# A change to a kernel

A Trainium2 kernel in raw Bass. Each change is traced through the code before it is run; then its result is given, and at the end why.

## The inputs

From the reference program:

~~~python
D_MODEL = 1024
BATCH = 1
SEQ = 1024
DEPTH = 1
CONV_CH = D_MODEL // 2
CONV_WIDTH = 31
N_HEADS = 8
HEAD_DIM = 64
ATTN_WIDTH = N_HEADS * HEAD_DIM
D_FF = ((8 * D_MODEL // 3 + 255) // 256) * 256
Q_BLOCK = 128
EPS = 1e-6
COL_SIZES = (2 * CONV_CH,
             ATTN_WIDTH,
             ATTN_WIDTH,
             ATTN_WIDTH,
             N_HEADS,
             D_MODEL,
             D_MODEL)
IN_COLS = sum(COL_SIZES)
COL_SPLITS = tuple(int(s) for s in np.cumsum(COL_SIZES)[:-1])
CTX_LEN = 256
GRID_W = 64
ATTN_HEADS = 4
ATTN_HEAD_DIM = 64
ATTN_V_DIM = 2 * ATTN_HEAD_DIM
ATTN_QK_W = ATTN_HEADS * 2 * ATTN_HEAD_DIM
ATTN_V_W = ATTN_HEADS * ATTN_V_DIM
CONV_W = 512
CONV_K = 3
MIX_W = ATTN_V_W + CONV_W
PROJ_W = 2 * ATTN_QK_W + ATTN_V_W + 3 * CONV_W
ROPE_BASE = 10000.0
ROT_AXIS = ATTN_HEAD_DIM // 2
N_EXPERTS = 16
CAP_FACTOR = 2
D_EXPERT = 1024
_drawn_inputs = setup_inputs
def setup_inputs(seed=0):
    out = dict(first_inputs(seed))
    for name, value in second_inputs(seed + 1).items():
        if name != "x":
            out[name + "_2"] = value
    return out
def setup_inputs(seed=0):
    import zlib
    import numpy as np
    out = dict(_drawn_inputs(seed))
    spreads = {}
    factors = {'g_conv_ln': 3.253,
     'b_conv_ln': 3.644,
     'g_q': 5.788,
     'g_k': 4.73,
     'norm_post_ffn_2': 4.774,
     'lambda_q1_2': 3.608,
     'lambda_q2_2': 8.0,
     'lambda_k2_2': 8.0,
     'subln_g_2': 5.965}
    for name, (base, spread) in spreads.items():
        noise = np.random.default_rng([zlib.crc32(name.encode()), seed]).standard_normal(out[name].shape)
        drawn = base * np.exp(spread * noise) if base else spread * noise
        out[name] = __import__('jax').numpy.asarray(drawn.astype(out[name].dtype))
    for name, factor in factors.items():
        out[name] = (out[name] * factor).astype(out[name].dtype)
    return out
~~~

## The kernel

This version passes the check below. Parts that the changes do not touch are left out, as marked.

~~~python
from contextlib import ExitStack
import numpy as np
import concourse.bass as bass
from concourse import mybir
ALU = mybir.AluOpType
ACT = mybir.ActivationFunctionType
F32 = mybir.dt.float32
F32R = mybir.dt.float32r
U32 = mybir.dt.uint32
AX = mybir.AxisListType
P = 128
S = 1024
D = 1024
NT = S // P
# ... lines 15 to 20 left out
MISC = 1720
HALVES = (slice(0, 512), slice(512, 1024))
SHARED = (
    (("cols_T", 2), ("pj_mm", 32)),
    (("n1_T", 16), ("cum_mm", 1), ("qk_T", 32), ("ga_mm", 16), ("gb_mm", 16), ("n2_T", 16), ("ffu_mm", 4),
     ("a2_qk1", 32), ("sl_mm", 1)),
    (("glu_mm", 16), ("fg_mm", 2), ("fg_T", 1), ("pj_half", 32)),
    (("at_pTa", 64), ("ada_mm", 12), ("a2_pv", 32), ("mc_T", 1), ("xm_T", 8), ("ex_mm", 192)),
    (("at_pv", 64), ("ya_mm", 16), ("res_k", 3), ("md_T", 1), ("cx_T", 8), ("kc_mm", 4), ("n3_T", 16),
     ("a2_qk0", 32)),
    (("at_oT", 32), ("ln_sum", 2), ("ln_var", 2), ("yc_mm", 16), ("res_mm", 52), ("vc_mm", 4), ("qk2_mm", 16),
     ("v2_mm", 16), ("cv2_mm", 24), ("a2_pT", 96), ("rt_mm", 8), ("aff_T", 4), ("top_T", 1), ("AB_mm", 1),
     ("xs_T", 32), ("last_up", 1)),
    (("at_pTd", 32), ("ffg_mm", 4), ("a2_oT", 32), ("o2_mm", 8), ("hi_T", 32)),
    (("round", 2), ("n1_sq", 8), ("pj_v", 32), ("a2_val", 32), ("hi_hi", 32)),
    (("w_hi", 143), ("a2_exp1", 32)),
    (("n1_hi", 16), ("glu_sig", 8), ("cf", 1), ("fgT", 2), ("fg_a", 2), ("pj_sq", 32), ("a2_sq", 32), ("xm_a", 8),
     ("aff_exp", 2), ("h7_a", 1), ("e_hi", 192)),
    (("qk_ev", 32), ("a2_p", 96), ("ys", 30), ("n5_sq", 8), ("last_sq", 1)),
    (("at_exp", 64), ("ga", 16), ("gb", 16), ("ms_hi", 8), ("res_sq", 40), ("n3_hi", 16), ("c2_u", 8),
     ("a2_exp0", 32)),
    (("at_pta", 64), ("cn_hi", 8), ("n2_hi", 16), ("ffg", 4), ("vc", 4), ("qk2", 16), ("v2", 16), ("sk_hi", 24),
     ("o_hi", 8), ("o2_sq", 8), ("ex_silu", 32)),
    (("at_ot", 32), ("ln_sq", 8), ("ln_root", 2), ("os_hi", 4), ("cn", 8), ("n2_hat_a", 1),
     ("xc_sq", 2), ("cx_hi", 8), ("kc", 4), ("n3_a", 8), ("lm_exp", 1), ("mc_hi", 4)),
    (("mx_hi", 32), ("n4_sq", 8), ("xst_hi", 32)),
    (("n1_ms", 8), ("pj_nrm", 32), ("mx_lo", 32), ("o2_norm", 8)),
# ... lines 48 to 54 stand in the diff
     ("c2_m", 8), ("a2_max1", 32), ("n4_hat", 14)),
    (("at_rec", 64), ("ms_lo", 8), ("res", 52), ("subg", 1), ("lm", 5), ("a2_mix", 32), ("o2", 8), ("aff0", 5),
     ("tk_ix", 16), ("gT", 1), ("e_lo", 188), ("n5_hat", 8)),
    (("at_om", 64), ("ln_mid", 8), ("ln_rec", 2), ("mg_z", 16), ("n2_ms", 2), ("row_one", 2), ("mdr", 1),
     ("xc_ms", 2), ("md", 3), ("cx_lo", 8), ("rp", 8), ("mod_row", 3), ("sk_lo", 24), ("o_lo", 8), ("o2_ms", 8)),
    (("at_ptd", 32), ("ln_mul", 8), ("os_lo", 4), ("cn_lo", 8), ("mg_y", 16), ("n2_hat", 2), ("ffm", 4),
     ("xc_hat", 2), ("cx", 8), ("c2_o", 8), ("mc_lo", 4), ("sl", 1), ("lgs", 8), ("aff7", 5), ("tk", 32), ("ixf", 1),
     ("AB", 1), ("pick", 5), ("iT", 1), ("xst", 32), ("last_sum", 2), ("last_ms", 1), ("last_hat", 1),
     ("last_row", 1)),
    (("consts", 6), ("n1_inv", 8), ("zero", 1), ("qk_ones", 4), ("pj_inv", 32), ("a2_om", 32), ("anti", 2),
     ("o2_inv", 8), ("last_inv", 1)),
    (("pj_aug", 32), ("n2_inv", 2), ("xc_inv", 2), ("n3_inv", 2), ("a2_po", 64), ("n4_inv", 8), ("h7_p", 2),
     ("e_lp", 4), ("n5_inv", 8)),
)
def program(nc, a, out):
    with ExitStack() as ctx:
        Kernel(nc, ctx, a, out).emit()
class Stream:
    def __init__(self, name, raw, size):
        self.name, self.raw, self.size = name, raw, size
        self.items, self.done, self.slot, self.before, self.landed = [], [], [], [], []
        self.per_raw, self.made_hi, self.made_lo = [0] * len(raw), 0, 0
    def add(self, pieces, done):
        r = len(self.items) % len(self.raw)
        self.per_raw[r] += 16 * len(pieces)
        self.landed.append(self.per_raw[r])
        self.items.append(pieces)
# ... lines 82 to 92 left out
class Kernel:
# ... lines 94 to 101 left out
    def sem(self, name, count=None):
        chain = self.chain.get(name, ((name, 0),))
        first = chain[0][0]
        if first not in self.sems:
            self.sems[first] = self.ctx.enter_context(self.nc.semaphore(first))
        if count is None:
            return self.sems[first]
        before = [n for n, _ in chain].index(name)
        return self.sems[first], sum(c for _, c in chain[:before]) + count
# ... lines 111 to 119 left out
    def f(self, kb, *shape):
        return self.view(F32, kb, shape)
# ... lines 122 to 131 left out
    def memory(self):
        nc, a, m, f = self.nc, self.a, self.m, self.f
        self.base = base = (nc.sbuf_base + 31) // 32 * 32
        self.misc = nc.alloc_sbuf_tensor_at("misc", [P, MISC], F32, offset=base + 201 * 1024)
        self.ident_r, self.mask_r = [nc.alloc_sbuf_tensor_at(f"round{j}", [P, P], F32R, offset=base + 201 * 1024 + j * P * 4)
                                     for j in (0, 3)]
        self.ident = self.ident_r[:, 0:P].bitcast(F32)
        self.ps = self.ctx.enter_context(nc.psum_tensor("ps", [P, 8, 512], F32))
        dram = lambda n, *shape: nc.dram_tensor(n, shape, F32, kind="Internal").ap()
        self.xh_dram, self.ff_dram = dram("xhat_scratch", S, D), dram("ff_scratch", S, D)
        self.x3_dram, self.mod_dram = dram("x3_scratch", S, D), dram("mod_scratch", 2, 6 * D)
        self.x1_dram, self.hid_dram = dram("x1_scratch", S, D), dram("hid_scratch", 7 * FF // 2, 512)
        self.ffo_dram = dram("ffo_scratch", FF // 2, 2048)
        self.rows_dram = dram("rows_scratch", 4, D)
        self.x_in = a["x"].rearrange("o s d -> (o s) d")
        self.out_rows = self.out.rearrange("o s d -> (o s) d")
        self.eye, self.ones, self.tri, self.mask, self.nhalf = m(P), m(P), m(P), m(P), m(64)
        self.colsA, self.colsB, self.bfb, self.gqk = m(56), m(124), m(8), m(2)
        self.ss3, self.ss, self.inv = m(8, 3), m(8), m(8)
        self.cf = m(8, 2)
        self.two_eyes = m(8)
        o = self.mpos
        self.row_parts = [self.misc[:, o + j * P:o + (j + 1) * P] for j in range(2)] + [self.tri, self.mask]
        self.zf, self.zb, self.lf = m(64), m(64), m(64)
        self.Lp, self.cc, self.ncc = m(8, 8), m(8, 8), m(8, 8)
        self.rows_a, self.rows_b, self.crow = f(104, P), f(104.5, P), f(105, P)
        self.where, row = {}, 0
        for name, n in (("g_mix", 8), ("g_ffn", 8), ("norm_pre_mix_2", 8), ("norm_pre_ffn_2", 8), ("b_dw", 4),
                        ("g_conv_ln", 4), ("b_conv_ln", 4), ("conv_w", 12)):
# ... lines 161 to 167 stand in the diff
        self.SQ = [f(86.0625 + j, 256) for j in range(2)]
        self.OM = [f(88.0625, P), m(P)]
        self.PB = [f(89 + 4 * j, 1024) for j in range(2)]
        self.PT = [f(97 + 4 * j, 8, P) for j in range(2)]
        self.OT = f(105, 4, 1024)
        self.st4, self.iv4 = [m(4), m(4)], [m(4), m(4)]
        self.nmax, self.rsum, self.rinv = [m(1), m(1)], [m(1), m(1)], [m(1), m(1)]
        self.GA, self.rs = f(64, 8, 1024), f(96, 1024)
        self.CNh = [self.r((100, 193, 197, 165)[ct], 1024) for ct in range(4)]
        self.CNl = [self.r(137 + 4 * ct, 1024) for ct in range(4)]
        self.OTh, self.OTl = self.r(121, 4, 1024), self.r(105, 4, 1024)
        self.sg = [f(96 + 2 * j, 512) for j in range(2)]
        self.X, self.MS = f(105, 8, 1024), self.pair(0, 32, 8, 1024)
        self.jk = [[f(145 + 2 * j, 512) for j in range(2)], 2 * [f(165, 512)]]
        self.H2 = self.pair(0, 32, 8, 1024)
        self.first_tiles = [f(o, 512) for o in (140, 142, 145, 147)]
        self.second_tiles = [f(o, 512) for o in (149, 151)]
        self.out_raw = [f(o, 2048) for o in (137, 145, 193)]
        self.bq = [[f(96 + 8 * k + 2 * j, 512) for j in range(4)] for k in range(4)]
        piece = lambda k, j: self.r(96 + 8 * k + 2 * j, 512)
        self.TT = {"T1": [self.pair(64 + 2 * k, 72 + 2 * k, 512) for k in range(4)],
                   "T2": [self.pair(80 + 2 * k, 88 + 2 * k, 512) for k in range(4)],
                   "T3": [(piece(k, 0), piece(k, 1)) for k in range(4)],
                   "T4": [(piece(k, 2), piece(k, 3)) for k in range(4)]}
        self.snap1, self.snap16, self.snap165 = f(128, 512), [f(130, 512), f(132, 512)], f(134, 512)
        self.S1 = [f(136, 512), f(138, 512)]
        self.fraw = [[f(32 + 4 * k + 2, 512) for k in range(4)], [f(4 * k + 2, 512) for k in range(4)]]
# ... lines 195 to 244 left out
    def col(self, name, i):
        return self.colsA[:, self.where[name] + i:self.where[name] + i + 1]
# ... lines 247 to 254 left out
        for mt in range(4):
# ... lines 256 to 265 left out
        for mt in range(8):
# ... lines 267 to 269 left out
        for mt in range(8):
# ... lines 271 to 293 left out
        for mt in range(4):
# ... lines 295 to 306 left out
        for ct in range(4):
# ... lines 308 to 426 left out
        sp, a, sem = self.sp, self.a, self.sem
# ... lines 428 to 444 left out
        pool, sem = self.pool, self.sem
# ... lines 446 to 471 left out
    def pool_sums_load(self, m, j):
        n = self.SUM_SETS[j].index(m)
        if n:
            self.pool.wait_ge(*self.sem(f"t_out{j}", 16 * n))
# ... lines 476 to 478 left out
    def pool_sums_make(self, m, j):
        pool, sem = self.pool, self.sem
# ... lines 481 to 489 left out
        pool.dma_start(self.ffo_dram[m * P:(m + 1) * P, :], self.out_raw[j]).then_inc(sem(f"t_out{j}"), 16)
# ... lines 491 to 502 left out
    def act_rows(self):
        act, a, sem = self.act, self.a, self.sem
        vec = lambda v: v.rearrange("o (c p) -> (o c) p", p=P)
        for name in ("g_mix", "g_ffn", "norm_pre_mix_2", "norm_pre_ffn_2", "b_dw", "g_conv_ln", "b_conv_ln"):
# ... lines 507 to 511 left out
    def act_front(self):
        act, sem = self.act, self.sem
# ... lines 514 to 519 left out
        def high(n):
            half, f = n // 8, n % 8
            act.wait_ge(*sem("n1_T", n + 1))
            act.activation(self.HT[0][:, f, HALVES[half]], self.ps[:, self.n1_bank(n), :], ACT.Copy,
                           scale=self.col("g_mix", f)).then_inc(sem("n1_hi"), 1)
# ... lines 525 to 531 left out
        act.wait_ge(*sem("cols", 1))
# ... lines 533 to 540 left out
    def dve_front(self):
        dve, sem, ps = self.dve, self.sem, self.ps
# ... lines 543 to 548 left out
        def low(n):
            half, f = n // 8, n % 8
            dve.wait_ge(*sem("n1_hi", n + 1))
            dve.scalar_tensor_tensor(
                out=self.HT[1][:, f, HALVES[half]], in0=ps[:, self.n1_bank(n), :], scalar=self.col("g_mix", f),
                in1=self.HT[0][:, f, HALVES[half]].bitcast(F32), op0=ALU.mult, op1=ALU.subtract).then_inc(
                sem("n1_lo"), 1)
# ... lines 556 to 558 left out
        dve.tensor_copy(self.colsA, ps[:, 7, 0:56]).then_inc(sem("cols"), 1)
        dve.wait_ge(*sem("cols", 1))
# ... lines 561 to 578 left out
    def pe_front(self):
        pe, sem, ps, ident = self.pe, self.sem, self.ps, self.ident
# ... lines 581 to 588 left out
        for i in range(4):
            pe.wait_ge(*sem("n1_hat", i + 1))
            if i == 0:
                pe.wait_ge(*sem("cols", 1))
# ... lines 593 to 598 left out
    def pe_turn_rest(self):
        pe, sem = self.pe, self.sem
        for f in range(8):
            if f >= 6:
                pe.wait_ge(*sem("n1_lo", f + 3))
# ... lines 604 to 608 left out
    def pe_glu(self):
        pe, sem = self.pe, self.sem
        for mt in range(4):
            for part in range(2):
                (w,) = self.operand(self.ws, 2 * mt + part)
                for hf in range(2):
                    n = 4 * mt + 2 * part + hf
                    if n == 7:
                        pe.wait_ge(*sem("cols", 3))
                    elif n < 8:
                        pe.wait_ge(*sem("n1_lo", (1, 9)[n] if n < 2 else 16))
                    elif part == 0:
                        pe.wait_ge(*sem("glu_sig", 2 * (mt - 2) + hf + 1))
                    else:
                        pe.wait_ge(*sem("glu", 2 * (mt - 2) + hf + 1))
                    for k in range(8):
                        if n < 2:
                            pe.wait_ge(*sem("n1_lo", 8 * n + k + 1))
# ... lines 627 to 633 left out
    def pe_turn_taps(self):
        pe, sem, ps, ident = self.pe, self.sem, self.ps, self.ident
        pe.wait_ge(*sem("n1_lo", 16))
# ... lines 637 to 639 left out
    def act_glu(self):
        for mt in range(4):
            self.high(self.ws, 2 * mt + 3)
            for hf in range(2):
                n = 4 * mt + hf
                self.act.wait_ge(*self.sem("glu_mm", n + 1))
                self.act.activation(self.CA[:, mt, HALVES[hf]], self.ps[:, n % 8, :], ACT.Sigmoid).then_inc(
                    self.sem("glu_sig"), 1)
            self.high(self.ws, 2 * mt + 4)
    def dve_glu(self):
        for mt in range(4):
            self.low(self.ws, 2 * mt + 4)
            if mt == 1:
                self.dve.wait_ge(*self.sem("cols_T", 2))
                self.dve.tensor_copy(self.colsB, self.ps[:, 7, 64:188]).then_inc(self.sem("cols"), 1)
                self.dve.tensor_copy(self.cf.rearrange("p k r -> p r k"),
                                     self.ps[:, 7, 192:208].rearrange("p (r k) -> p r k", r=2)).then_inc(
                    self.sem("cols"), 1)
            for hf in range(2):
                n = 4 * mt + 2 + hf
                c = self.CA[:, mt, HALVES[hf]]
                self.dve.wait_ge(*self.sem("glu_sig", 2 * mt + 2))
                self.dve.wait_ge(*self.sem("glu_mm", n + 1))
                self.dve.tensor_tensor(c, self.ps[:, n % 8, :], c, ALU.mult).then_inc(self.sem("glu"), 1)
    def pe_forget(self):
        pe, sem, ps = self.pe, self.sem, self.ps
# ... lines 666 to 673 left out
    def pe_turn_forget(self):
        pe, sem, ps = self.pe, self.sem, self.ps
        pe.wait_ge(*sem("glu", 5))
        pe.wait_ge(*sem("fgT", 2))
        pe.wait_ge(*sem("fg_two", 1))
# ... lines 679 to 681 left out
    def act_forget(self):
        act, sem = self.act, self.sem
        act.wait_ge(*sem("cols", 3))
# ... lines 685 to 688 left out
            act.copy(self.fgT[0:16, HALVES[hf]], self.ps[0:16, hf, :]).then_inc(sem("fgT"), 1)
        self.high(self.ws, self.i_pj + 6)
        act.wait_ge(*sem("fg_d", 3))
        act.activation(self.zb, self.zb, ACT.Exp, scale=-1.0).then_inc(sem("fg_a"), 1)
        act.wait_ge(*sem("fg_a", 1))
        act.activation(self.zb, self.zb, ACT.Ln, bias=1.0).then_inc(sem("fg_a"), 1)
    def dve_forget(self):
        dve, sem = self.dve, self.sem
        dve.wait_ge(*sem("round", 1))
        dve.tensor_tensor(self.two_eyes[0:16, :], self.ident[0:16, 0:8], self.ident[0:16, 8:16], ALU.add).then_inc(
            sem("fg_two"), 1)
        self.low(self.ws, self.i_pj + 6)
        dve.wait_ge(*sem("fg_T", 1))
        by8 = lambda x: x.rearrange("p (a b) -> p a b", a=8)
        dve.tensor_tensor(by8(self.zf), by8(self.ps[:, 2, 0:64]),
                          self.bfb.rearrange("p (o b) -> p o b", o=1).to_broadcast([P, 8, 8]), ALU.add).then_inc(
            sem("fg_d"), 1)
        dve.wait_ge(*sem("fg_d", 1))
        dve.tensor_scalar(self.zb, self.zf, -1.0, None, ALU.mult).then_inc(sem("fg_d"), 1)
        dve.wait_ge(*sem("fg_d", 2))
        dve.tensor_tensor(self.zb, self.zb, self.zf, ALU.max).then_inc(sem("fg_d"), 1)
        dve.wait_ge(*sem("fg_a", 2))
        dve.scalar_tensor_tensor(out=self.lf, in0=self.zf, scalar=0.0, in1=self.zb, op0=ALU.min,
                                 op1=ALU.subtract).then_inc(sem("fg_d"), 1)
        for i in range(1, 8):
            dve.wait_ge(*sem("fg_d", 3 + i))
            dve.tensor_tensor(self.Lp[:, i, :], self.Lp[:, i - 1, :], self.lf[:, (i - 1) * 8:i * 8],
# ... lines 716 to 723 stand in the diff
                dve.wait_ge(*sem("cols", 3))
                for j in range(2):
                    dve.wait_ge(*sem(f"t_out{j}", 64))
# ... lines 727 to 737 stand in the diff
            self.pool.memset(self.QK[j][:, 0:2, 64:65], 1.0).then_inc(self.sem("qk_ones"), 1)
            self.pool.memset(self.QK[j][:, 2:4, 65:66], 1.0).then_inc(self.sem("qk_ones"), 1)
    def pe_cumulate(self):
        pe, sem, ps = self.pe, self.sem, self.ps
        pe.wait_ge(*sem("fg_d", 11))
        pe.wait_ge(*sem("glu", 7))
        self.mm(ps[:, 6, 0:64], self.ones, self.Lp.rearrange("p a b -> p (a b)"), True, False)
        self.mm(ps[:, 6, 0:64], self.tri, self.lf, False, True).then_inc(sem("cum_mm"), 1)
    def dve_cumulate(self):
        dve, sem = self.dve, self.sem
        dve.wait_ge(*sem("cum_mm", 1))
        dve.tensor_copy(self.cc.rearrange("p a b -> p (a b)"), self.ps[:, 6, 0:64]).then_inc(sem("cc"), 1)
        dve.tensor_scalar(self.ncc.rearrange("p a b -> p (a b)"), self.ps[:, 6, 0:64], -1.0, None,
                          ALU.mult).then_inc(sem("cc"), 1)
    UNITS = [(i, h) for i in range(NT) for h in range(2)]
    def wide_before(self, g, u):
        return 8 * g + max(0, u - 8)
    def tile_bank(self, t):
        return (5, 7)[t % 2]
    def scores_of(self, u):
        b0, kw = 2 * (u % 2), (self.UNITS[u][0] + 1) * P
        return b0, self.ps[:, b0:b0 + 1 + (kw > 512), :].rearrange("p a b -> p (a b)")[:, 0:kw]
    def unit(self, s, back):
        n = s - 4 - back
        return (n // 16, n % 16) if 0 <= n < 64 else (None, None)
    def tile(self, s, back):
# ... lines 764 to 773 left out
            self.pe_dense(s, 0)
            g, u = self.unit(s, 0)
            if g is not None:
                self.pe_scores(g, u)
            if s == 0:
                self.pe_turn_forget()
            g, u = self.unit(s, 2)
            if g is not None:
                self.pe_values(g, u)
            g, u = self.unit(s, 1)
            if g is not None:
                self.pe_turn_p(g, u, 0)
            self.pe_dense(s, 1)
            if s == 1:
                self.pe_cumulate()
            if g is not None and u >= 8:
                self.pe_turn_p(g, u, 1)
    def pe_dense(self, s, part):
        quarter = 2 * (s % 2) + part
        if s < 64:
            self.pe_project(s // 16, s % 16 // 2, quarter)
        elif s < 70:
            self.pe_gate_tile((s - 64) // 2, quarter)
    def act_attention(self):
        for s in range(71):
            if s == 64:
                self.high(self.ws, self.i_ga + 2)
# ... lines 801 to 806 stand in the diff
            g, t = self.tile(s, 2)
            if g is not None:
                self.act_squares(g, t)
            g, t = self.tile(s, 3)
            if g is not None:
                self.act_turn_qk(g, t)
            g, u = self.unit(s, 3)
            if g is not None and u % 2:
                self.act_copy_o(g, u)
            g, u = self.unit(s, 0)
            if g is not None:
                self.act_exp(g, u)
            g, u = self.unit(s, 1)
            if g is not None:
                self.act_copy_p(g, u)
            g, t = self.tile(s, 2)
            if g is not None:
                self.act_values(g, t)
# ... lines 825 to 831 stand in the diff
                self.dve_cumulate()
            if s == 64:
                self.low(self.ws, self.i_ga + 2)
            elif s and s % 16 == 15:
                self.low(self.ws, min(self.i_pj + 6 * (s // 16 + 1) + 3, self.i_ga + 1))
            elif s and s % 16 == 0:
                self.low(self.ws, self.i_pj + 6 * (s // 16 + 1))
            tg, t = self.tile(s, 2)
            if tg is not None:
                self.dve_mean_squares(tg, t)
            g, u = self.unit(s, 0)
            if g is not None:
                self.dve_largest(g, u)
            g, u = self.unit(s, 1)
            if g is not None:
                self.dve_inverse_sum(g, u)
            g, u = self.unit(s, 2)
            if g is not None:
                self.dve_scale(g, u)
            if tg is not None:
                self.dve_normed(tg, t)
            taps = self.TAPS[s % 16] if 4 <= s < 64 else 2 * (s % 16 > 0)
            if taps == 3:
                self.dve_taps(1)
            g, u = self.unit(s, 1)
            if g is not None and u >= 8:
                self.dve_copy_p(g, u)
            self.dve_taps(min(taps, 2))
    def pe_project(self, g, t, quarter):
        pe, sem, ps = self.pe, self.sem, self.ps
# ... lines 862 to 866 left out
        elif quarter == 0:
            pe.wait_ge(*sem(("glu_sig", "glu")[t], 8))
# ... lines 869 to 877 left out
        act, sem = self.act, self.sem
# ... lines 879 to 891 left out
        dve, sem = self.dve, self.sem
# ... lines 893 to 899 left out
        dve.tensor_scalar(self.st4[j], self.st4[j], 1.0 / 64, EPS, ALU.mult, ALU.add).then_inc(sem("pj_ms"), 1)
    def dve_normed(self, g, t):
        dve, sem = self.dve, self.sem
        pq, pk, _ = self.segments(g, t)
        n, j = 8 * g + t, t % 2
        dve.wait_ge(*sem("pj_inv", n + 1))
        if n >= 2:
            dve.wait_ge(*sem("qk_T", n - 1))
        for q, src in ((0, pq), (1, pk)):
            m = dve.tensor_tensor(
                self.QK[j][:, 2 * q:2 * q + 2, 0:64], src.rearrange("p (h d) -> p h d", h=2),
                self.iv4[j][:, 2 * q:2 * q + 2].rearrange("p (h o) -> p h o", o=1).to_broadcast([P, 2, 64]), ALU.mult)
        m.then_inc(sem("pj_nrm"), 1)
    def pool_project(self):
        pool, sem = self.pool, self.sem
        for n in range(4 * NT):
            g, t = n // NT, n % NT
            j = t % 2
            pool.wait_ge(*sem("pj_ms", n + 1))
            if n >= 2:
                pool.wait_ge(*sem("pj_nrm", n - 1))
            pool.tensor_tensor(self.iv4[j], self.st4[j], self.nhalf[:, 0:4], ALU.pow).then_inc(sem("pj_inv"), 1)
            if n == 0:
                pool.wait_ge(*sem("cc", 2))
                pool.wait_ge(*sem("qk_ones", 4))
            if n >= 2:
                pool.wait_ge(*sem("qk_T", n - 1))
# ... lines 927 to 932 stand in the diff
        pe.wait_ge(*sem("pj_aug", 8 * g + t + 1))
        pe.wait_ge(*sem("pj_nrm", 8 * g + t + 1))
        for q in range(4):
            m = pe.transpose(ps[0:66, self.tile_bank(t), q * P:(q + 1) * P], self.QK[t % 2][:, q, :], self.ident)
        m.then_inc(sem("qk_T"), 1)
    def act_turn_qk(self, g, t):
        act, sem = self.act, self.sem
        v = self.ps[0:66, self.tile_bank(t), :].rearrange("p (q n) -> p q n", q=4)
        sl = slice(t * P, (t + 1) * P)
        act.wait_ge(*sem("qk_T", 8 * g + t + 1))
        if g:
            act.wait_ge(*sem("at_qk", 16 * g))
        act.activation(self.QT[0:66, :, sl], v[:, 0:2, :], ACT.Copy, scale=self.gqk[0:66, 0:1])
        act.activation(self.KT[0:66, :, sl], v[:, 2:4, :], ACT.Copy, scale=self.gqk[0:66, 1:2]).then_inc(
            sem("qk_ev"), 1)
    def pe_scores(self, g, u):
        pe, sem = self.pe, self.sem
        i, h = self.UNITS[u]
        kw = (i + 1) * P
        b0, _ = self.scores_of(u)
        pe.wait_ge(*sem("qk_ev", 8 * g + i + 1))
        if g or u >= 2:
            pe.wait_ge(*sem("at_exp", 16 * g + u - 1))
        else:
            pe.wait_ge(*sem("fg_d", 1))
            pe.wait_ge(*sem("glu", 6))
        for c0 in range(0, kw, 512):
# ... lines 960 to 967 left out
        dve, sem = self.dve, self.sem
# ... lines 969 to 974 left out
        act, sem = self.act, self.sem
# ... lines 976 to 984 left out
        pe, sem, ps = self.pe, self.sem, self.ps
# ... lines 986 to 1000 left out
        act, sem = self.act, self.sem
# ... lines 1002 to 1007 left out
        dve, sem, j = self.dve, self.sem, u % 2
# ... lines 1009 to 1014 left out
        dve, sem, j = self.dve, self.sem, u % 2
# ... lines 1016 to 1020 left out
        pe, sem = self.pe, self.sem
# ... lines 1022 to 1035 left out
        dve, sem = self.dve, self.sem
# ... lines 1037 to 1044 left out
        pe, sem = self.pe, self.sem
# ... lines 1046 to 1051 left out
        act, sem, i = self.act, self.sem, self.UNITS[u][0]
# ... lines 1053 to 1060 left out
        pe, sem = self.pe, self.sem
        mt, hf = n // 2, n % 2
# ... lines 1063 to 1077 left out
        mt, hf = n // 2, n % 2
# ... lines 1079 to 1082 left out
    def pe_gate_a(self):
        pe, sem, ps = self.pe, self.sem, self.ps
        for mt in range(8):
# ... lines 1086 to 1089 left out
            if mt == 3:
                pe.wait_ge(*sem("ln_add", 3))
# ... lines 1092 to 1094 left out
                for hf in range(2):
                    self.mm(ps[:, 4 + hf, :], self.ones, self.CA[:, 0, HALVES[hf]], True, True).then_inc(sem("ln_sum"), 1)
            if mt == 5:
                pe.wait_ge(*sem("ln_add", 6))
                for hf in range(2):
                    self.mm(ps[:, 4 + hf, :], self.ones, self.CA[:, 0, HALVES[hf]], True, True).then_inc(sem("ln_var"), 1)
    def act_gate_a(self):
        act, sem, ps = self.act, self.sem, self.ps
        act.wait_ge(*sem("at_pv", 64))
        for mt in range(8):
# ... lines 1105 to 1108 left out
            if mt == 3:
                for n in range(8):
                    hf, ct = n // 4, n % 4
                    act.wait_ge(*sem("ln_mid", n + 1))
                    act.activation(self.CA[:, ct, HALVES[hf]], self.CO[:, ct, HALVES[hf]], ACT.Square).then_inc(
                        sem("ln_sq"), 1)
            if mt == 5:
                for hf in range(2):
                    r = self.rs[:, HALVES[hf]]
                    act.wait_ge(*sem("ln_ms", hf + 1))
                    act.activation(r, r, ACT.Sqrt).then_inc(sem("ln_root"), 1)
            if mt == 6:
                self.act_normed()
    def act_normed(self):
        act, sem = self.act, self.sem
        act.wait_ge(*sem("at_ot", 32))
        act.wait_ge(*sem("ln_var", 2))
        for c in range(4):
            act.activation(self.OTh[:, c, :], self.OT[:, c, :], ACT.Copy).then_inc(sem("os_hi"), 1)
        for n in range(8):
            hf, ct = n // 4, n % 4
            v = self.CO[:, ct, HALVES[hf]]
            act.wait_ge(*sem("ln_mul", n + 1))
            act.activation(v, v, ACT.Silu, bias=self.col("b_conv_ln", ct), scale=self.col("g_conv_ln", ct)).then_inc(
                sem("cn"), 1)
            act.wait_ge(*sem("cn", n + 1))
            act.activation(self.CNh[ct][:, HALVES[hf]], v, ACT.Copy).then_inc(sem("cn_hi"), 1)
    def dve_gate_a(self):
# ... lines 1137 to 1145 stand in the diff
                dve.wait_ge(*sem("ln_add", 2))
                dve.tensor_tensor(self.CA[:, 0, :], self.CA[:, 0, :], self.CA[:, 1, :], ALU.add).then_inc(sem("ln_add"), 1)
                for n in range(8):
                    hf, ct = n // 4, n % 4
                    v = self.CO[:, ct, HALVES[hf]]
                    dve.wait_ge(*sem("ln_sum", hf + 1))
                    dve.scalar_tensor_tensor(out=v, in0=ps[:, 4 + hf, :], scalar=-1.0 / 512, in1=v, op0=ALU.mult,
                                             op1=ALU.add).then_inc(sem("ln_mid"), 1)
            if mt == 4:
                dve.wait_ge(*sem("ln_sq", 8))
                for c in (0, 2):
                    dve.tensor_tensor(self.CA[:, c, :], self.CA[:, c, :], self.CA[:, c + 1, :], ALU.add).then_inc(
                        sem("ln_add"), 1)
                dve.wait_ge(*sem("ln_add", 5))
                dve.tensor_tensor(self.CA[:, 0, :], self.CA[:, 0, :], self.CA[:, 2, :], ALU.add).then_inc(sem("ln_add"), 1)
            if mt == 5:
                for hf in range(2):
                    r = self.rs[:, HALVES[hf]]
                    dve.wait_ge(*sem("ln_var", hf + 1))
                    if hf == 0:
                        dve.wait_ge(*sem("at_pv", 64))
                    dve.tensor_scalar(r, ps[:, 4 + hf, :], 1.0 / 512, EPS, ALU.mult, ALU.add).then_inc(sem("ln_ms"), 1)
                    dve.wait_ge(*sem("ln_root", hf + 1))
                    dve.reciprocal(r, r).then_inc(sem("ln_rec"), 1)
                    dve.wait_ge(*sem("ln_rec", hf + 1))
                    for ct in range(4):
                        v = self.CO[:, ct, HALVES[hf]]
                        dve.tensor_tensor(v, v, r, ALU.mult).then_inc(sem("ln_mul"), 1)
            if mt == 6:
# ... lines 1175 to 1178 left out
                for n in range(8):
                    hf, ct = n // 4, n % 4
                    dve.wait_ge(*sem("cn_hi", n + 1))
                    dve.tensor_tensor(self.CNl[ct][:, HALVES[hf]], self.CO[:, ct, HALVES[hf]],
                                      self.CNh[ct][:, HALVES[hf]].bitcast(F32), ALU.subtract).then_inc(sem("cn_lo"), 1)
    def pe_merge(self):
        pe, sem, ps = self.pe, self.sem, self.ps
        for mt in range(8):
# ... lines 1187 to 1196 left out
            wc, wa = self.operand(self.ws, self.i_mg + 2 * mt + 1)
            for hf in range(2):
# ... lines 1199 to 1202 left out
                else:
                    pe.wait_ge(*sem("ln_ms", 2))
                for k in range(4):
                    t = self.mm3(ps[:, 4 + hf, :], (wc[0][:, k], wc[1][:, k]),
# ... lines 1207 to 1219 left out
        act, sem = self.act, self.sem
        for mt in range(8):
# ... lines 1222 to 1232 left out
        dve, sem, ps = self.dve, self.sem, self.ps
        dve.wait_ge(*sem("ga", 16))
        for mt in range(8):
# ... lines 1236 to 1272 left out
    def act_square(self, last, b, i, c0, cols):
# ... lines 1274 to 1277 left out
        self.act.activation(self.jk[last][i % 2][:, 0:cols], self.X[:, i, c0:c0 + cols], ACT.Square,
# ... lines 1279 to 1314 left out
        pe, sem, base = self.pe, self.sem, self.out_base(s)
# ... lines 1316 to 1339 left out
        pe, sem, base = self.pe, self.sem, self.out_base(s)
# ... lines 1341 to 1372 left out
        pe, sem = self.pe, self.sem
# ... lines 1374 to 1391 left out
        pe, sem = self.pe, self.sem
# ... lines 1393 to 1397 left out
    def act_n2_high(self, n):
        self.act.wait_ge(*self.sem("n2_T", n + 1))
        self.act.activation(self.H2[0][:, n % 8, HALVES[n // 8]], self.ps[:, self.n2_bank(n), :], ACT.Copy,
                            scale=self.col("g_ffn", n % 8)).then_inc(self.sem("n2_hi"), 1)
    def act_norm2(self, i):
        act, sem = self.act, self.sem
# ... lines 1404 to 1427 left out
    def dve_n2_low(self, n):
# ... lines 1429 to 1432 left out
        self.dve.scalar_tensor_tensor(
            out=self.H2[1][:, f, HALVES[half]], in0=self.ps[:, self.n2_bank(n), :], scalar=self.col("g_ffn", f),
# ... lines 1435 to 1498 left out
        before = q - (2 if half else 4)
# ... lines 1500 to 1509 left out
        sp, sem = self.sp, self.sem
# ... lines 1511 to 1518 left out
        dve, sem = self.dve, self.sem
# ... lines 1520 to 1537 left out
        pe, sem = self.pe, self.sem
# ... lines 1539 to 1547 left out
        dve, sem = self.dve, self.sem
# ... lines 1549 to 1559 left out
        pool, sem = self.pool, self.sem
# ... lines 1561 to 1566 left out
        pool, sem = self.pool, self.sem
# ... lines 1568 to 1570 left out
    def act_right_whole(self, n):
        act, sem = self.act, self.sem
# ... lines 1573 to 1579 left out
        act.activation(self.bq[n % 4][1 + (n >= 12)], self.ps[:, self.n2_bank(n), :], ACT.Copy,
                       scale=self.col("g_ffn", n % 8)).then_inc(sem("bt"), 1)
    def dve_right_sums(self, k):
        dve, sem = self.dve, self.sem
# ... lines 1584 to 1598 left out
        act, sem = self.act, self.sem
# ... lines 1600 to 1605 left out
        dve, sem = self.dve, self.sem
# ... lines 1607 to 1611 left out
        sp, sem = self.sp, self.sem
# ... lines 1613 to 1624 left out
        pool, sem = self.pool, self.sem
# ... lines 1626 to 1633 left out
        dve, sem = self.dve, self.sem
# ... lines 1635 to 1641 left out
        act, sem = self.act, self.sem
# ... lines 1643 to 1654 left out
        dve, sem = self.dve, self.sem
# ... lines 1656 to 1663 left out
        pe, sem, ps = self.pe, self.sem, self.ps
# ... lines 1665 to 1690 left out
        dve, sem = self.dve, self.sem
# ... lines 1692 to 1698 left out
        pe, sem = self.pe, self.sem
# ... lines 1700 to 1735 left out
        act, sem = self.act, self.sem
# ... lines 1737 to 1762 left out
        dve, sem = self.dve, self.sem
# ... lines 1764 to 1790 left out
        dve, sem = self.dve, self.sem
# ... lines 1792 to 1811 left out
    def pool_keep(self, m, names):
        places = dict(zip(("A11", "A12", "S1", "A22"), self.hidden_pair(m)))
        places.update(S2=places["A11"], S3=places["A22"], S4=places["A12"])
        for name in names:
            if name[0] == "S":
# ... lines 1817 to 1823 left out
        pool, sem = self.pool, self.sem
# ... lines 1825 to 1902 left out
        pool, sem = self.pool, self.sem
# ... lines 1904 to 1956 left out
    def sp_down(self):
        sp, sem = self.sp, self.sem
# ... lines 1959 to 1961 left out
        for j in range(3):
            sp.wait_ge(*sem(f"t_out{j}", 16 * len(self.SUM_SETS[j])))
# ... lines 1964 to 1981 left out
        act, sem = self.act, self.sem
# ... lines 1983 to 1994 left out
        dve, sem = self.dve, self.sem
# ... lines 1996 to 1999 left out
        pe, sem = self.pe, self.sem
# ... lines 2001 to 2008 left out
        pe, sem = self.pe, self.sem
# ... lines 2010 to 2096 left out
        pool, sem = self.pool, self.sem
# ... lines 2098 to 2122 left out
        dve, sem = self.dve, self.sem
# ... lines 2124 to 2134 left out
        dve, sem, modT = self.dve, self.sem, self.modT
# ... lines 2136 to 2159 left out
        pe, sem = self.pe, self.sem
# ... lines 2161 to 2173 left out
        dve, sem = self.dve, self.sem
# ... lines 2175 to 2187 left out
        pe, sem, ps = self.pe, self.sem, self.ps
        XC = self.XC
        for mt in range(4):
# ... lines 2191 to 2199 left out
        pe, sem, XC = self.pe, self.sem, self.XC
# ... lines 2201 to 2212 left out
        act, sem, ps = self.act, self.sem, self.ps
        for mt in range(4):
# ... lines 2215 to 2225 left out
        pe, sem = self.pe, self.sem
# ... lines 2227 to 2241 left out
        act, sem = self.act, self.sem
# ... lines 2243 to 2266 left out
        dve, sem = self.dve, self.sem
# ... lines 2268 to 2295 left out
        pool, sem = self.pool, self.sem
# ... lines 2297 to 2306 left out
        pool, sem = self.pool, self.sem
# ... lines 2308 to 2316 left out
        dve, sem = self.dve, self.sem
        dve.wait_ge(*sem("places", 48))
        dve.tensor_reduce(self.turn_sign, self.rot, AX.X, ALU.add, negate=True).then_inc(sem("rp_sign"), 1)
# ... lines 2320 to 2322 left out
        dve, sem = self.dve, self.sem
# ... lines 2324 to 2335 left out
        pe, sem, ps = self.pe, self.sem, self.ps
# ... lines 2337 to 2369 left out
        act, sem, ps = self.act, self.sem, self.ps
# ... lines 2371 to 2402 left out
        dve, sem = self.dve, self.sem
# ... lines 2404 to 2465 left out
        pe, sem, ps = self.pe, self.sem, self.ps
        for ct in range(4):
# ... lines 2468 to 2492 left out
        act, sem = self.act, self.sem
# ... lines 2494 to 2496 left out
        for ct in range(4):
# ... lines 2498 to 2506 left out
    def dve_conv2(self):
        dve, sem, ps, u = self.dve, self.sem, self.ps, self.u2
        self.dve_stack(0, ("Q0", "K0", "C0", "Q1"))
        for ct in range(4):
# ... lines 2511 to 2523 left out
            tap = lambda j: self.col("conv_w", j * 4 + ct)
            dve.wait_ge(*sem("c2_m", 2 * ct + 2))
            dve.tensor_scalar(o, u, tap(1), None, ALU.mult).then_inc(sem("c2_tap"), 1)
            dve.wait_ge(*sem("c2_tap", 3 * ct + 1))
            dve.scalar_tensor_tensor(out=o[:, 1:], in0=u[:, 0:S - 1], scalar=tap(0), in1=o[:, 1:], op0=ALU.mult,
                                     op1=ALU.add).then_inc(sem("c2_tap"), 1)
            dve.wait_ge(*sem("c2_tap", 3 * ct + 2))
            dve.scalar_tensor_tensor(out=o[:, 0:S - 1], in0=u[:, 1:], scalar=tap(2), in1=o[:, 0:S - 1], op0=ALU.mult,
# ... lines 2532 to 2542 left out
        pool, a, sem = self.pool, self.a, self.sem
# ... lines 2544 to 2559 left out
        dve, sem, lam, c, t = self.dve, self.sem, self.lams, self.lamc, self.lt
# ... lines 2561 to 2593 left out
        pe, sem = self.pe, self.sem
# ... lines 2595 to 2610 left out
        pe, sem, ps = self.pe, self.sem, self.ps
# ... lines 2612 to 2660 left out
        act, sem, ps = self.act, self.sem, self.ps
# ... lines 2662 to 2736 left out
        dve, sem = self.dve, self.sem
# ... lines 2738 to 2743 left out
        dve, sem, ps = self.dve, self.sem, self.ps
# ... lines 2745 to 2790 left out
        pool, sem = self.pool, self.sem
# ... lines 2792 to 2807 left out
        sp, sem = self.sp, self.sem
# ... lines 2809 to 2819 left out
        pool, sem = self.pool, self.sem
# ... lines 2821 to 2862 left out
        pe, sem = self.pe, self.sem
# ... lines 2864 to 2871 left out
        pe, sem = self.pe, self.sem
# ... lines 2873 to 2898 left out
        act, sem = self.act, self.sem
# ... lines 2900 to 2921 left out
        dve, sem = self.dve, self.sem
# ... lines 2923 to 2959 left out
        dve, sem, x = self.dve, self.sem, self.scr4[i % 3]
# ... lines 2961 to 2974 left out
        pe, sem = self.pe, self.sem
# ... lines 2976 to 2983 left out
        dve, sem = self.dve, self.sem
# ... lines 2985 to 2993 left out
        dve, sem = self.dve, self.sem
# ... lines 2995 to 3003 left out
        dve, sem, n = self.dve, self.sem, a1 - a0
# ... lines 3005 to 3019 left out
        pe, sem = self.pe, self.sem
# ... lines 3021 to 3032 left out
        act, sem = self.act, self.sem
# ... lines 3034 to 3038 left out
        dve, sem = self.dve, self.sem
# ... lines 3040 to 3047 left out
        pe, sem = self.pe, self.sem
# ... lines 3049 to 3061 left out
        pe, sem, ps = self.pe, self.sem, self.ps
# ... lines 3063 to 3077 left out
        act, sem = self.act, self.sem
# ... lines 3079 to 3086 left out
        dve, sem, ps = self.dve, self.sem, self.ps
# ... lines 3088 to 3126 left out
        sp, sem = self.sp, self.sem
# ... lines 3128 to 3156 left out
    def pool_experts(self):
        pool, sem = self.pool, self.sem
# ... lines 3159 to 3166 left out
        for e in range(NE - 1):
# ... lines 3168 to 3170 left out
            pool.indirect_dma_start(
                self.ff_dram, bass.IndirectOffsetOnAxis(ap=self.iT[:, e:e + 1], axis=0), self.YS, None,
                bounds_check=S - 1, compute_op=ALU.add).then_inc(sem("scat"), 16)
# ... lines 3174 to 3179 left out
        for dst, rows, name in ((self.XS, self.ff_dram, "dma_lf"), (self.last_x, self.out_rows, "dma_lx")):
            pool.indirect_dma_start(
                dst, None, rows, bass.IndirectOffsetOnAxis(ap=self.iT[:, NE - 1:NE], axis=0),
                bounds_check=S - 1).then_inc(sem(name), 16)
    def tokens_of(self, e):
        return (self.YS, "xs1", 16) if e == 1 else (self.XS, "xs0", 16 * max(e, 1))
    def pool_gather(self, e):
        dst, name, _ = self.tokens_of(e)
        self.pool.indirect_dma_start(
            dst, None, self.xh_dram, bass.IndirectOffsetOnAxis(ap=self.iT[:, e:e + 1], axis=0),
            bounds_check=S - 1).then_inc(self.sem(name), 16)
# ... lines 3191 to 3391 left out
    def pool_out(self):
# ... lines 3393 to 3407 left out
        pool.indirect_dma_start(
            self.out_rows, bass.IndirectOffsetOnAxis(ap=self.iT[:, NE - 1:NE], axis=0), self.XS,
            None, bounds_check=S - 1).then_inc(sem("dma_last"), 16)
# ... lines 3411 to 3464 left out
        self.pe_ffn()
        self.pe_context_keys()
        self.pe_norm3()
        self.pe_qkv2()
        self.pe_conv2()
        self.pe_attention2()
        self.pe_wout2()
        self.pe_router()
        self.pe_experts()
    def scalar_program(self):
        self.act_rows()
        self.act_front()
        self.act_glu()
        self.act_forget()
        self.act_attention()
        self.act_gate_a()
        self.act_merge()
        self.act_wout()
        self.act_ffn()
        self.act_context_keys()
        self.act_norm3()
        self.act_qkv2()
        self.act_conv2()
        self.act_attention2()
        self.act_wout2()
        self.act_router()
        self.act_first_parts()
# ... lines 3492 to 3498 stand in the diff
        self.dve_attention()
        self.dve_gate_a()
        self.dve_merge()
        self.dve_wout()
        self.dve_ffn()
        self.dve_norm3()
        self.dve_qkv2()
        self.dve_conv2()
        self.dve_attention2()
        self.dve_wout2()
        self.dve_router()
        self.dve_experts()
        self.dve_out()
    def pool_program(self):
        self.pool_front()
        self.pool_ones()
        self.pool_project()
        self.pool_residual()
        self.pool_norm2()
        self.pool_ffn()
        self.pool_load_mod()
        self.pool_norm3()
        self.pool_rope()
        self.pool_lambda()
        self.pool_conv2()
        self.pool_attention2()
        self.pool_wout2()
# ... lines 3526 to 3540 left out
_INS = ["x", "g_mix", "w_in", "b_forget", "w_dw", "b_dw", "g_conv_ln", "b_conv_ln", "w_conv_out", "g_q", "g_k",
# ... lines 3542 to 3560 left out
def kernel(**inputs):
# ... lines 3562 to 3571 left out
    o = nc.dram_tensor("out_0_dram", (1, S, D), F32, kind="ExternalOutput").ap()
# ... lines 3573 to 3575 left out
~~~

## The check

Each version is built for the chip and then run in the instruction-level simulator with its race detector on. The run must end, and the outputs must be finite and agree with the reference within bounds. A version can fail by a data race, a semaphore race, a deadlock, NaN or inf, wrong values, a read of memory that it has not written, or a refusal by the build. The simulator fills memory that was never written with NaN and refuses most reads of bytes that still belong to an earlier tile.

## Change 1, to the kernel above

~~~diff
--- before.py
+++ after.py
@@ -48,7 +48,7 @@
     (("cols", 3), ("cc", 2), ("pj_st", 32)),
     (("n1_hat", 8), ("pj_ms", 32)),
     (("w_lo", 143), ("a2_fac", 96), ("n4_ms", 8), ("hid", 32), ("out_dve", 4)),
-    (("n1_lo", 16), ("glu", 8), ("fg_two", 1), ("fg_d", 11), ("taps", 124), ("ln_add", 6), ("ln_ms", 2),
+    (("n1_lo", 16), ("glu", 8), ("fg_two", 1), ("fg_d", 11), ("taps", 93), ("taps_p", 31), ("ln_add", 6), ("ln_ms", 2),
      ("mg_add", 16), ("n2_ss", 2), ("ada", 16), ("n3_ss", 2), ("n3_lo", 16), ("rp_sign", 2), ("rp_sin", 8),
      ("c2_tap", 12), ("a2_max0", 32), ("wrm", 3), ("xm_d", 8), ("hi_lo", 32), ("n5_ms", 8)),
     (("at_max", 64), ("n2_lo", 16), ("asum", 128), ("n3_ms", 2), ("n3_hat", 2), ("n3_d", 8), ("rp_cos", 8),
@@ -161,7 +161,7 @@
             self.where[name] = row
             row += n
         self.HT = self.pair(0, 32, 8, 1024)
-        self.CA, self.CO = f(121, 4, 1024), f(137, 4, 1024)
+        self.CA, self.CO, self.tap = f(121, 4, 1024), f(137, 4, 1024), f(193, 1024)
         self.fgT = f(105, 1024)
         self.QT, self.KT, self.VV = f(64, 2, 1024), f(72, 2, 1024), [f(80, 8, P), f(165, 8, P)]
         self.QK = [f(84 + 1.03125 * j, 4, 66) for j in range(2)]
@@ -716,8 +716,8 @@
                               ALU.add).then_inc(sem("fg_d"), 1)
     def dve_taps(self, n):
         dve, sem = self.dve, self.sem
-        for k in range(self.taps, min(self.taps + n, 124)):
-            tap, ct = k // 4, k % 4
+        for k in range(self.taps, min(self.taps + n, 93)):
+            tap, ct = k // 3, k % 3
             wc = self.colsB[:, (30 - tap) * 4 + ct:(30 - tap) * 4 + ct + 1]
             if tap == 0:
                 dve.wait_ge(*sem("glu", 8))
@@ -727,11 +727,29 @@
                 dve.tensor_scalar(self.CO[:, ct, :], self.CA[:, ct, :], wc, self.col("b_dw", ct), ALU.mult,
                                   ALU.add).then_inc(sem("taps"), 1)
             else:
-                dve.wait_ge(*sem("taps", k - 3))
+                dve.wait_ge(*sem("taps", k - 2))
                 dve.scalar_tensor_tensor(out=self.CO[:, ct, tap:], in0=self.CA[:, ct, 0:S - tap], scalar=wc,
                                          in1=self.CO[:, ct, tap:], op0=ALU.mult, op1=ALU.add).then_inc(
                     sem("taps"), 1)
-        self.taps = min(self.taps + n, 124)
+        self.taps = min(self.taps + n, 93)
+    def pool_taps(self, n):
+        pool, sem = self.pool, self.sem
+        c = self.CO[:, 3, :]
+        for k in range(self.taps_pool, min(self.taps_pool + n, 31)):
+            wc = self.colsB[:, (30 - k) * 4 + 3:(30 - k) * 4 + 4]
+            if k == 0:
+                pool.wait_ge(*sem("glu", 8))
+                pool.wait_ge(*sem("cols", 3))
+                for j in range(3):
+                    pool.wait_ge(*sem(f"t_out{j}", (64, 64, 48)[j]))
+                pool.tensor_scalar(c, self.CA[:, 3, :], wc, self.col("b_dw", 3), ALU.mult, ALU.add).then_inc(
+                    sem("taps_p"), 1)
+            else:
+                pool.wait_ge(*sem("taps_p", k))
+                pool.tensor_scalar(self.tap[:, k:], self.CA[:, 3, 0:S - k], wc, None, ALU.mult).then_inc(sem("tap_p"), 1)
+                pool.wait_ge(*sem("tap_p", k))
+                pool.tensor_tensor(c[:, k:], c[:, k:], self.tap[:, k:], ALU.add).then_inc(sem("taps_p"), 1)
+        self.taps_pool = min(self.taps_pool + n, 31)
     def pool_ones(self):
         self.pool.wait_ge(*self.sem("n1_T", 16))
         for j in range(2):
@@ -801,6 +819,7 @@
             elif s and s % 16 == 15:
                 if s == 63:
                     self.act.wait_ge(*self.sem("t_out2", 48))
+                    self.act.wait_ge(*self.sem("taps_p", 31))
                 self.high(self.ws, min(self.i_pj + 6 * (s // 16 + 1) + 3, self.i_ga + 1))
             elif s and s % 16 == 0:
                 self.high(self.ws, self.i_pj + 6 * (s // 16 + 1))
@@ -825,7 +844,7 @@
             if s in (67, 69):
                 self.act_gate_tile((s - 67) // 2)
         self.act_gate_tile(2)
-    TAPS = (3, 3, 2, 3, 1, 1, 1, 1, 1, 1, 1, 1, 2, 3, 1, 1)
+    TAPS = (2, 2, 2, 2, 1, 1, 1, 1, 1, 1, 1, 1, 2, 2, 1, 1)
     def dve_attention(self):
         for s in range(71):
             if s == 2:
@@ -927,6 +946,7 @@
             heads = lambda x: x[:, t, 2 * g:2 * g + 2].rearrange("p (h o) -> p h o", o=1)
             pool.tensor_copy(self.QK[j][:, 0:2, 65:66], heads(self.cc))
             pool.tensor_copy(self.QK[j][:, 2:4, 64:65], heads(self.ncc)).then_inc(sem("pj_aug"), 1)
+            self.pool_taps(1)
     def pe_turn_qk(self, g, t):
         pe, sem, ps = self.pe, self.sem, self.ps
         pe.wait_ge(*sem("pj_v", 8 * g + t + 1))
@@ -1137,9 +1157,10 @@
         dve, sem, ps = self.dve, self.sem, self.ps
         for mt in range(8):
             self.low(self.ws, self.i_ga + mt + 3)
-            self.dve_taps(4 if mt < 2 else 124)
+            self.dve_taps(4 if mt < 2 else 93)
             if mt == 3:
-                dve.wait_ge(*sem("taps", 124))
+                dve.wait_ge(*sem("taps", 93))
+                dve.wait_ge(*sem("taps_p", 31))
                 for c in range(2):
                     dve.tensor_tensor(self.CA[:, c, :], self.CO[:, 2 * c, :], self.CO[:, 2 * c + 1, :], ALU.add).then_inc(
                         sem("ln_add"), 1)
@@ -3492,7 +3513,7 @@
         self.act_experts()
         self.act_out()
     def vector_program(self):
-        self.taps = 0
+        self.taps, self.taps_pool = 0, 0
         self.dve_front()
         self.dve_glu()
         self.dve_forget()
~~~

### Trace

1. The hunks, in order.
 - SHARED: `("taps", 124)` becomes `("taps", 93), ("taps_p", 31)` in the row that starts with `n1_lo`. `tap_p` is in no printed row.
 - memory: a new `self.tap = f(193, 1024)`, 4 KiB at 193..197 KiB.
 - `dve_taps`: 93 taps over ct 0..2, with the wait `k - 2`.
 - `pool_taps`: new. It works on CO[:, 3], reads CA[:, 3] and colsB, writes `tap`, and uses semaphores `taps_p` and `tap_p`.
 - `act_attention`: at s == 63 a wait on `taps_p` 31.
 - TAPS: smaller counts.
 - `pool_project`: `self.pool_taps(1)` after each `pj_aug`.
 - `dve_gate_a`: limits of 93 and a wait on `taps_p` 31.
 - `vector_program`: sets `taps_pool`.

2. DVE arithmetic. With k // 3 and k % 3, k = 0,1,2 are tap 0 of ct 0,1,2. k = 3 is tap 1 of ct 0 and needs k = 0, which is increment 1; `k - 2` = 1. k = 92 is tap 30 of ct 2 and needs k = 89, which is increment 90; `k - 2` = 90. Counted on DVE's own increments, the waits are exact, and 31 * 3 = 93.

3. Pool arithmetic. k = 0 initialises the whole row, and k = 1..30 multiply into `tap`, then add. Wait `tap_p` k precedes the add of trip k, and wait `taps_p` k precedes the multiply of trip k. There are 31 increments of `taps_p` and 30 of `tap_p`. `pool_project` makes 32 calls, so 31 taps fit. The column index `(30 - k) * 4 + 3` agrees with the old formula at ct 3.

4. Legality. Pool operands are CO, CA, colsA, colsB and `tap`, all SBUF. The two-input `tensor_tensor` on Pool already appears as the pow. No PSUM operand is added. For `tap`, [k:] is written before [k:] is read in the same trip, behind a wait.

5. Is 193..197 KiB free? `out_raw[2]` is f(193, 2048), written out by the Pool DMAs counted in `t_out2`. The k = 0 trip waits t_out 64, 64, 48, which are 4, 4 and 3 DMAs of 16. CNh[1] also uses r(193, 1024), but in gate_a, after at_ot 32, well past the ACT wait on taps_p 31 at s == 63. The ws stream use after s == 63 sits behind that same wait. The region is closed as far as the printed lines show.

6. Does `taps_p` have a semaphore of its own? `sem` takes `first = chain[0][0]`, so every name of a row is one physical semaphore, and a count is `sum(c for _, c in chain[:before]) + count`. Before `taps` stand 16 + 8 + 1 + 11 = 36. So taps n is the value 36 + n, and taps_p n is 36 + 93 + n = 129 + n. The total before ln_add is 160, which is the old value, so ln_add is unmoved. Nothing adds an offset to an increment: `.then_inc(sem("taps_p"), 1)` adds 1 to whatever the value is.

7. The scheme therefore needs all 93 increments of taps to come before the first of taps_p. What orders them? The waits before Pool's k = 0 are glu 8, cols 3, t_out and the ones of `pool_project` (pj_ms, cc 2, qk_ones). None mentions taps 93. The two families come from two engines and overlap.

8. The DVE side by hand. Outside 4 <= s < 64 the count is `2 * (s % 16 > 0)`, so s = 1 issues k = 0,1 and s = 2 issues k = 2,3. k = 3 waits for value 37, k = 4 for 38 and k = 5 for 39. Pool's k = 0 comes in project trip n = 0, after cc 2, so in the same stretch of steps. Its increment may fall before or after DVE's later tap waits.
 Example: k = 6 waits for 40, meant as taps 4, the completion of k = 3 that it reads through CO[:, 0]. DVE increments of k = 0,1,2 plus Pool's one also make 36 + 4 = 40. Two different sets of increments add up to that value. The Trainium skill says that on VectorE a same-engine read-after-write needs a semaphore, so the wait matters.

9. Is Pool's increment perhaps ordered with those waits by another path? Pool's tap 0 follows pj_inv 1 and pj_aug 1. DVE waits pj_inv 1 in `dve_normed` for tile 0, which Pool raises before its tap, so this does not place the tap's increment. DVE can issue tap waits directly after that `dve_normed` while Pool's 1024-column tap is running. The increment is not ordered with these waits.

10. Pool's own progress. In trip n = 1 pool_taps k = 1 waits `taps_p` 1 = 130. At that time the value is 36 + 1 + the DVE taps done. 130 needs all 93 of these. Pool is stuck before trip n = 2, so pj_inv 3 never comes. DVE reaches `dve_normed` for tile 2, waits pj_inv 3, and has issued at most about a dozen taps. Neither can go on: a circular wait, certain if the run gets that far.

11. Other places. ACT at s = 63 waits 160, which is also behind that cycle. The `taps_pool = 0` line is in `vector_program`; whether that is called before `pool_program` stands in lines left out. The new `tap_p` takes a further semaphore, and the total in use cannot be formed from what is printed.

12. Weighing. The deepest fault is that two engines increment one physical semaphore with counts that presume a sequence. It shows in two ways. From Pool's first tap, DVE's tap waits can be met by Pool's increment, unordered with them. Afterwards Pool's wait for 130 and DVE's wait for pj_inv 3 close a cycle. The mixed waits come some steps earlier than the tile-2 stall, and no schedule provides the missing order, so the race detector is expected to report the shared semaphore first. The hang is the near alternative.

Verdict before the run: it fails with a semaphore race (chance of passing: 2 in 100).

### Result

The version failed with a semaphore race.

~~~text
SemaphoreRace: DVE (I-20697) waits for semaphore $108 n1_lo >= 39, which can be met by Pool (I-25876) (incremented it to 39) and also by DVE (I-20691) (incremented it to 40), DVE (I-20693) (incremented it to 41), DVE (I-20695) (incremented it to 42): on hardware the wait may pass after either.
~~~

## Trying a fix

Steps 7 and 8 found this. The message's wait for 39 is taps 3 after the offset 36; DVE's increments to 40, 41 and 42 and Pool's to 39 all land on row semaphore n1_lo. Pool's counts need a semaphore outside that row, as step 10's cycle also requires.

~~~diff
--- before.py
+++ after.py
@@ -49,5 +49,5 @@
     (("n1_hat", 8), ("pj_ms", 32)),
     (("w_lo", 143), ("a2_fac", 96), ("n4_ms", 8), ("hid", 32), ("out_dve", 4)),
-    (("n1_lo", 16), ("glu", 8), ("fg_two", 1), ("fg_d", 11), ("taps", 93), ("taps_p", 31), ("ln_add", 6), ("ln_ms", 2),
+    (("n1_lo", 16), ("glu", 8), ("fg_two", 1), ("fg_d", 11), ("taps", 93), ("ln_add", 6), ("ln_ms", 2),
      ("mg_add", 16), ("n2_ss", 2), ("ada", 16), ("n3_ss", 2), ("n3_lo", 16), ("rp_sign", 2), ("rp_sin", 8),
      ("c2_tap", 12), ("a2_max0", 32), ("wrm", 3), ("xm_d", 8), ("hi_lo", 32), ("n5_ms", 8)),
@@ -746,7 +746,7 @@
                     sem("taps_p"), 1)
             else:
-                pool.wait_ge(*sem("taps_p", k))
-                pool.tensor_scalar(self.tap[:, k:], self.CA[:, 3, 0:S - k], wc, None, ALU.mult).then_inc(sem("tap_p"), 1)
-                pool.wait_ge(*sem("tap_p", k))
+                pool.wait_ge(*sem("taps_p", 2 * k - 1))
+                pool.tensor_scalar(self.tap[:, k:], self.CA[:, 3, 0:S - k], wc, None, ALU.mult).then_inc(sem("taps_p"), 1)
+                pool.wait_ge(*sem("taps_p", 2 * k))
                 pool.tensor_tensor(c[:, k:], c[:, k:], self.tap[:, k:], ALU.add).then_inc(sem("taps_p"), 1)
         self.taps_pool = min(self.taps_pool + n, 31)
@@ -820,5 +820,5 @@
                 if s == 63:
                     self.act.wait_ge(*self.sem("t_out2", 48))
-                    self.act.wait_ge(*self.sem("taps_p", 31))
+                    self.act.wait_ge(*self.sem("taps_p", 61))
                 self.high(self.ws, min(self.i_pj + 6 * (s // 16 + 1) + 3, self.i_ga + 1))
             elif s and s % 16 == 0:
@@ -1161,5 +1161,5 @@
             if mt == 3:
                 dve.wait_ge(*sem("taps", 93))
-                dve.wait_ge(*sem("taps_p", 31))
+                dve.wait_ge(*sem("taps_p", 61))
                 for c in range(2):
                     dve.tensor_tensor(self.CA[:, c, :], self.CO[:, 2 * c, :], self.CO[:, 2 * c + 1, :], ALU.add).then_inc(
~~~

taps_p now has its own semaphore, raised by Pool alone: 1 after tap 0, 2k after multiply k, 2k + 1 after add k, 61 at the end. tap_p disappears, so the number of semaphores does not grow. DVE's row keeps only DVE taps before ln_add, and the wait for 130 is gone. The remaining risks are hidden users of 193..197 KiB and ACT's wait at s == 63, whose tile-30 inputs likely arrive by s == 62. Chance of passing: 84 in 100.

The patched version passed the check.

The pass confirms that `taps_p` with its own counter, rising to 61, clears the race and that ACT's wait at s == 63 is met; it says nothing of a chip, where the patched version was not run. The patch cures the fault and adds no order beyond what the change intended: Pool keeps its 31 taps. Folding `tap_p` into `taps_p` was not tested alone. The forecast's s == 62 rests on left-out lines.

## Why change 1 failed

`sem` gives every name of a `SHARED` row one physical semaphore and only adds the counts of the names before it, while each increment adds just 1. An increment that a wait does not count, and that could meet it in place of a counted one, must be ordered after that wait or after the increments that the wait counts. Before the change DVE alone made all 124 taps, so its queue kept the increments in the order that the counts presume.

A chip is harmed too, by the code's arithmetic (not run): the cycle of step 10 hangs. The reported early wait alone likely leaves values intact: it fits k = 5, which reads what k = 2 wrote. k = 3 and k = 4 lie between, and the Trainium skill's VectorE page says that one intervening DVE op removed the stale read.

The trace in hindsight. Steps 6 to 8 decided it, and they hold, except for step 8's example.

Step 10's arithmetic holds: 36 + 1 + 93 = 130. The cycle was not run, and the patched version does not have it, since the wait for `taps_p` 1 is then met by Pool's own tap 0. Its "about a dozen taps" rests on `tile`, left out.

Step 5 leaned on left-out stream placement, and step 11 on the unseen call order and semaphore total. The pass shows that the call order and the semaphore total suit the patched version; the stream placement it bears out only in the simulator's run.

To carry over. When part of one engine's counted work moves to another engine, check whether the new semaphore name shares a physical counter with the old one. Offsets by earlier totals are safe if every earlier increment is ordered before the first later one. Without that order, check each wait: every increment that it does not count, and that could meet it in place of a counted one, must be ordered after the wait or after the increments that it counts.
